# A change to a kernel

A Trainium2 kernel in Tile. Each change is traced through the code before it is run; then its result is given, and at the end why.

## The inputs

From the reference program:

~~~python
D_MODEL = 1024
BATCH = 1
SEQ = 256
DEPTH = 1
HEAD_DIM = 64
GRID_W = 64
NA_HEADS = 8
NA_WIN_ROWS = 8
NA_WIN_COLS = 16
NA_QCOL_BLOCK = 16
NA_KCOL_BLOCK = NA_QCOL_BLOCK + NA_WIN_COLS
DIL_CONFIGS = ((128, 1), (512, 4), (2048, 16))
DIL_HEADS_PER_GROUP = 4
DIL_N_GROUPS = len(DIL_CONFIGS)
DIL_QBLOCK = 64
ROT_DIM = HEAD_DIM // 4
ROPE_THETA = 500000.0
NA_WIDTH = NA_HEADS * HEAD_DIM
DIL_WIDTH = DIL_N_GROUPS * DIL_HEADS_PER_GROUP * HEAD_DIM
DIL_OUT_WIDTH = DIL_HEADS_PER_GROUP * HEAD_DIM
IN_WIDTH = 3 * NA_WIDTH + 3 * DIL_WIDTH + 2 * D_MODEL
PEER_HEADS = 8
PEER_NKEYS = 128
PEER_NEXPERTS = PEER_NKEYS * PEER_NKEYS
PEER_QDIM = 256
PEER_TOPK = 16
PEER_CHUNK = 256
PLE_DIM = 256
RMS_EPS = 1e-6
CHUNK = 64
Q_BLOCK = 128
MIX_WIDTH = D_MODEL
POOL_WIDTH = MIX_WIDTH // 2
POOL_WINDOWS = (2, 4, 8, 16)
POOL_GROUPS = len(POOL_WINDOWS)
POOL_GROUP_DIM = POOL_WIDTH // POOL_GROUPS
ATTN_WIDTH = MIX_WIDTH - POOL_WIDTH
DIFF_HEAD_DIM = 64
D_FF = 2816
EPS = 1e-6
def setup_inputs(seed=0):
    out = dict(first_inputs(seed))
    for name, value in second_inputs(seed + 1).items():
        if name != "x":
            out[name + "_2"] = value
    return out
def setup_inputs(seed=0):
    import zlib
    import numpy as np
    out = dict(_drawn_inputs(seed))
    spreads = {}
    factors = {'qk_norm_na': 3.072,
     'qk_norm_dil': 3.832,
     'norm_ple': 5.058,
     'lambda_q1_2': 2.919,
     'conv_b_2': 5.147,
     'pool_scale_2': 2.752,
     'attn_norm_g_2': 3.005,
     'norm_ffn_g_2': 3.534}
    for name, (base, spread) in spreads.items():
        noise = np.random.default_rng([zlib.crc32(name.encode()), seed]).standard_normal(out[name].shape)
        drawn = base * np.exp(spread * noise) if base else spread * noise
        out[name] = jnp.asarray(drawn.astype(out[name].dtype))
    for name, factor in factors.items():
        out[name] = (out[name] * factor).astype(out[name].dtype)
    return out
~~~

## The kernel

This version passes the check below. Parts that the changes do not touch are left out, as marked.

~~~python
from contextlib import ExitStack, contextmanager
import numpy as np
import concourse.bass as bass
import concourse.tile as tile
from concourse import mybir
from concourse._compat import with_exitstack
F32 = mybir.dt.float32
F32R = mybir.dt.float32r
F16 = mybir.dt.float16
BF = mybir.dt.bfloat16
I32 = mybir.dt.int32
U32 = mybir.dt.uint32
AF = mybir.ActivationFunctionType
OP = mybir.AluOpType
AX = mybir.AxisListType
PSUM = bass.MemoryType.PSUM
P = 128
S = 256
D = 1024
KD = D // P
EPS = 1e-6
NEG = -1.0e30
NKEY = 128
TOPK = 16
NROUTE = 48
NFIRST = 112
TAIL = 2
LJ = 1
TPLE = 3
TMIX = 3
RP = 2
PA = 2
PB = 2
PC = 0
PD = 1
PE_ = 2
PF = 1
# ... lines 38 to 41 left out
DP = 1
ROWAT = 1
DSQ = ((0, 0),)
EARLY = 4
HOOK = 3
ROW2 = 2
KORDER = (0, 2, 1, 3, 4, 6, 5, 7)
WARM = 8
QSTEP = 2
USTEP = 1
STEPS = (2, 1, 2)
WIDTH = (3, 6)
MIX_ORDER = (4, 5, 6, 0, 1, 2, 3, 7)
GSCALE = 16384.0
NPAIR = 22
G_MIX, G_FFN, G_PLE, G_MIX2, G_FFN2 = 0, 8, 16, 24, 32
QK_NA, QK_DIL, P_SCALE, A_GAIN, CONV_W, CONV_B = 40, 42, 44, 48, 52, 184
N_SMALL = 228
C_ID, C_BONE, C_INVF = 0, 128, 256
N_CONST = 257
ROW = [TOPK // (r + 1) for r in range(TOPK)]
OFF = [sum(ROW[:r]) for r in range(TOPK)]
NCAND = sum(ROW)
class HL:
    def __init__(self, hi, lo):
        self.hi, self.lo = hi, lo
    def __getitem__(self, i):
        return HL(self.hi[i], self.lo[i])
class Stream:
    def __init__(self, ctx, tc, nc, units, raw_bufs=4, part_bufs=3):
        self.tc, self.nc, self.units = tc, nc, units
        self.raw_bufs, self.ahead = raw_bufs, part_bufs - 1
        self.raw_pool = ctx.enter_context(tc.tile_pool(name="wraw", bufs=raw_bufs))
        self.part_pools = [ctx.enter_context(tc.tile_pool(name="wpart", bufs=part_bufs))]
        self.raw, self.part = {}, {}
        self.product = None
        self.loaded = self.split_to = self.used = 0
    def extend(self, ctx, bufs):
        self.part_pools.append(ctx.enter_context(self.tc.tile_pool(name="wpart2", bufs=bufs)))
        self.ahead += bufs
    def pieces(self, i, w):
        return [slice(0, w)] if i else [slice(0, w // 2), slice(w // 2, w)]
    def load(self, n):
        while self.loaded < min(n, len(self.units)):
            src = self.units[self.loaded]
            w = src.shape[1]
            r = self.raw_pool.tile([P, 1024], F32, name="wr", tag="wr")
            for c in self.pieces(self.loaded, w):
                self.nc.sync.dma_start(r[:, c], src[:, c])
            self.raw[self.loaded] = (r, w)
            self.loaded += 1
    def split(self, n):
        while self.split_to < min(n, len(self.units)):
            i = self.split_to
            self.load(i + 1)
            r, w = self.raw.pop(i)
            pool = self.part_pools[i % len(self.part_pools)]
            hi = pool.tile([P, 1024], F32R, name="wh", tag="wh")
            lo = pool.tile([P, 1024], F32R, name="wl", tag="wl")
            for c in self.pieces(i, w):
                self.last = [self.nc.scalar.activation(hi[:, c], r[:, c], AF.Copy).ins,
                             self.nc.vector.tensor_tensor(lo[:, c], r[:, c], hi[:, c].bitcast(F32), op=OP.subtract).ins]
            self.part[i] = HL(hi, lo)
            self.split_to += 1
            self.load(self.split_to + self.raw_bufs)
    @contextmanager
    def first(self):
        with ExitStack() as order:
            for e in self.last + ([] if self.product is None else [self.product]):
                order.enter_context(self.tc.issue_after(e))
            yield
    def get(self, ahead=None):
        i = self.used
        self.split(i + 1 + (self.ahead if ahead is None else ahead))
        self.used += 1
        return self.part.pop(i)
class Background:
    def __init__(self, stream):
        self.stream = stream
        self.jobs = []
        self.width = 1
    def add(self, gen):
        self.jobs.append(gen)
    def step(self, n=1):
        for _ in range(n):
            done = []
            for job in self.jobs[:self.width]:
                try:
                    with self.stream.first():
                        next(job)
                except StopIteration:
                    done.append(job)
            self.jobs = [j for j in self.jobs if j not in done]
    def drain(self):
        while self.jobs:
            self.step()
class Order:
    def __init__(self, tc, nc):
        self.tc, self.nc = tc, nc
        self.engines = [e.engine for e in (nc.tensor, nc.vector, nc.scalar)]
        self.start = self.stop = None
        self.last = {}
    def edge(self, after, before):
        info = mybir.DependencyInfo(mybir.DependencyClass.NoSync, mybir.DependencyReason.DATA)
        self.tc.add_manual_dep(after, before.name, info, reason="order")
    def in_turn(self, ins):
        for i, j in zip(ins, ins[1:]):
            self.edge(j.ins, i.ins)
    def begin(self):
        self.close()
        self.start, self.last = len(self.nc.cur_bb.bb.instructions), {}
    def end(self):
        if self.start is None:
            return
        for i in self.nc.cur_bb.bb.instructions[self.start:]:
            if i.engine in self.engines:
                if i.engine in self.last:
                    self.edge(i, self.last[i.engine])
                self.last[i.engine] = i
        self.start, self.stop = None, len(self.nc.cur_bb.bb.instructions)
    def close(self):
        if self.stop is None:
            return
        for i in self.nc.cur_bb.bb.instructions[self.stop:]:
            if i.engine in self.last and i.engine in self.engines[1:]:
                self.edge(i, self.last[i.engine])
        self.stop = None
def pause(n):
    for _ in range(n):
        yield
def run(gen):
    for _ in gen:
        pass
@with_exitstack
def block_kernel(ctx, tc, nc, a, out, dbg=None):
    TT, TS, STT, ACT = nc.vector.tensor_tensor, nc.vector.tensor_scalar, nc.vector.scalar_tensor_tensor, nc.scalar.activation
    MM = nc.tensor.matmul
    def debug(name, ap):
        if dbg is not None and name in dbg:
            nc.sync.dma_start(dbg[name], ap)
    cst = ctx.enter_context(tc.tile_pool(name="cst", bufs=1))
    keep = ctx.enter_context(tc.tile_pool(name="keep", bufs=1))
    pmm = ctx.enter_context(tc.tile_pool(name="pmm", bufs=2, space=PSUM))
    ptr = ctx.enter_context(tc.tile_pool(name="ptr", bufs=2, space=PSUM))
    def even(pool, shape, name, dtype=F32, bufs=None):
        t = pool.tile([P, 512 // (4 if dtype in (F32, U32) else 2)], dtype, name=name, **({} if bufs is None else {"bufs": bufs}))
        n = int(np.prod(shape))
        v = t[:, :n]
        if len(shape) > 1:
            v = v.rearrange("p (a b) -> p a b", a=shape[0])
        return v
    x = keep.tile([P, 2, D], F32, name="x")
    def load_x(n):
        for t in range(2):
            c = slice(n * 512, (n + 1) * 512)
            nc.sync.dma_start(x[:, t, c], a["x"][t][:, c])
    ident = cst.tile([P, P], F32, name="ident")
    nc.scalar.dma_start(ident, a["con"][:, :P])
    load_x(0)
    small = cst.tile([P, N_SMALL], F32, name="small")
    nc.scalar.dma_start(small, a["small"])
    nc.scalar.preload_act_table_set("natural_log_exp_and_others")
    eps = cst.tile([P, 1], F32, name="eps")
    nc.vector.memset(eps, EPS)
    ones = cst.tile([P, P], F32, name="ones")
    nc.vector.memset(ones, 1.0)
    p = ptr.tile([P, P], F32, name="warm", tag="mm")
    for i in range(WARM):
        nc.tensor.matmul(p, lhsT=ones, rhs=ones, start=True, stop=True)
    mhalf = cst.tile([P, 2], F32, name="mhalf")
    nc.vector.memset(mhalf, -0.5)
    identb = cst.tile([P, P], BF, name="identb")
    nc.vector.tensor_copy(identb, ident)
    sums = cst.tile([P, 8], F32, name="sums")
    cst.tile([P, 32], F32, name="room")
# ... lines 217 to 234 left out
    for g in range(NPAIR):
        units += [a["w_up"][g], a["w_up"][NPAIR + g]]
        if g > 2:
            units.append(a["w_down"][g - 3])
    units += [a["w_down"][g] for g in range(NPAIR - 3, NPAIR)]
    st = Stream(ctx, tc, nc, units, raw_bufs=4, part_bufs=3)
    st.load(1)
    load_x(1)
    st.load(4)
    bg = Background(st)
    order = Order(tc, nc)
    hT = HL(keep.tile([P, KD, S], F32R, name="h_hi"), keep.tile([P, KD, S], F32R, name="h_lo"))
    def mm3(o, l, r, start, stop):
        MM(o, lhsT=l.hi, rhs=r.hi, start=start, stop=False)
        MM(o, lhsT=l.hi, rhs=r.lo, start=False, stop=False)
        st.product = MM(o, lhsT=l.lo, rhs=r.hi, start=False, stop=stop).ins
    def split(dst, src):
        ins = ACT(dst.hi, src, AF.Copy)
        TT(dst.lo, src, dst.hi.bitcast(F32), op=OP.subtract)
        return ins
    def even_odd(ap):
        return ap.rearrange("p (t n) -> p n t", t=2)
    def in_order(ap):
        return ap.rearrange("p (n t) -> p n t", t=2)
    def rms_rstd(pool, small_pool=None):
        if small_pool is not None or isinstance(pool, type):
            own = small_pool or pool
            ss, rstd = own.tile([P, 2, 2], F32, name="ss"), own.tile([P, 2], F32, name="rstd")
        else:
            ss, rstd = even(pool, (2, 2), "ss"), even(pool, (2,), "rstd")
        for n in range(2):
            for t in range(2):
                junk = pool.tile([P, 512], BF, name=f"junk{int((n, t) in DSQ)}", bufs=1)
                c = slice(n * 512, (n + 1) * 512)
                if (n, t) in DSQ:
                    STT(junk, x[:, t, c], 1.0 / D, x[:, t, c], op0=OP.mult, op1=OP.mult, accum_out=ss[:, n, t:t + 1])
                else:
                    ACT(junk, x[:, t, c], AF.Square, scale=1.0 / 32, accum_out=ss[:, n, t:t + 1])
        STT(ss[:, 0, :], ss[:, 0, :], EPS, ss[:, 1, :], op0=OP.add, op1=OP.add)
        order.end()
        nc.gpsimd.tensor_tensor(rstd, ss[:, 0, :], mhalf, op=OP.pow)
        return rstd
    class Norm:
        def __init__(self, g0, ordered=False, second=None):
            self.g0, self.ordered, self.tiles, self.second = g0, ordered, {}, second
        def transposes(self, t, n):
            for k2 in (2 * n, 2 * n + 1):
                if k2 not in self.tiles:
                    if self.second is None and k2 >= 2:
                        p = pacc.tile([P, 512], F32, name=f"acc{2 * (k2 - 2)}")
                    else:
                        p = (ptr if k2 < 2 else self.second).tile([P, 512], F32, name="tr", tag="mm")
                    self.tiles[k2] = p.rearrange("p (j s) -> p j s", j=2)
                for j in range(2):
                    k = 2 * k2 + j
                    nc.tensor.transpose(self.tiles[k2][:, j, t * P:(t + 1) * P], x[:, t, k * P:(k + 1) * P], ident)
        def evacuate(self, n, part=slice(0, 4)):
            for k in KORDER[4 * n:4 * n + 4][part]:
                g = small[:, self.g0 + k:self.g0 + k + 1]
                src, dst = self.tiles[k // 2][:, k % 2, :], hT[:, k, :]
                if self.ordered:
                    src, dst = even_odd(src), HL(in_order(dst.hi), in_order(dst.lo))
                ACT(dst.hi, src, AF.Identity, scale=g)
                STT(dst.lo, src, g, dst.hi.bitcast(F32), op0=OP.mult, op1=OP.subtract)
        def rest(self):
            self.transposes(1, 1)
            self.evacuate(1)
    def token_row(pool, rstd, ordered=False):
        dg = pool.tile([P, 2, P], F32, name="dg", bufs=1)
        for t in range(2):
            TS(dg[:, t, :], ident, rstd[:, t:t + 1], None, op0=OP.mult)
        p = ptr.tile([P, S], F32, name="row", tag="mm")
        MM(p, lhsT=ones, rhs=dg, start=True, stop=True)
        row = pool.tile([P, S], F32, name="row", bufs=1)
        if ordered:
            ACT(in_order(row), even_odd(p), AF.Copy)
        else:
            ACT(row, p, AF.Copy)
        return row
    def rescale(pool, row, dst, bufs=2):
        for k in range(0, KD, 2):
            r = pool.tile([P, 2, S], F32, name="rsc", bufs=bufs)
            TT(r, hT.hi[:, k:k + 2, :].bitcast(F32), hT.lo[:, k:k + 2, :].bitcast(F32), op=OP.add)
            TT(r, r, row[:, None, :].to_broadcast([P, 2, S]), op=OP.mult)
            split(dst[:, k:k + 2, :], r)
            yield
    def feature_unit(o, w, rhs, half=None):
        for i, k in enumerate(KORDER):
            if i == HOOK and half is not None:
                half()
            mm3(o, w[:, k * P:(k + 1) * P], rhs[:, k, :], i == 0, i == KD - 1)
    def new_acc():
        return [pacc.tile([P, 512], F32, name=f"acc{i}") for i in range(4)]
    def token_unit(acc, w, lhs, k, first, last):
        for t in range(2):
            for n in range(2):
                mm3(acc[2 * t + n], lhs[:, k, t * P:(t + 1) * P], w[:, n * 512:(n + 1) * 512], first, last)
    def finish(acc, lhs_k, add, norm=None, tokens_first=False):
        if norm is not None:
            order.begin()
        ws = [st.get(len(lhs_k) - 1 - i) for i in range(len(lhs_k))]
        quarters = [(t, n) for t in range(2) for n in range(2)] if tokens_first else [(t, n) for n in range(2) for t in range(2)]
        for b, (t, n) in enumerate(quarters):
            for i, w in enumerate(ws):
                l, k = lhs_k[i]
                mm3(acc[2 * t + n], l[:, k, t * P:(t + 1) * P], w[:, n * 512:(n + 1) * 512], False, i == len(ws) - 1)
            add(t, n)
            if len(st.part_pools) > 1:
                st.split(st.used + max(1, b))
            elif b in (1, 3):
                st.split(st.used + b // 2 + 1)
            if norm is not None and b:
                if b == 3:
                    norm.evacuate(0, slice(EARLY, 4))
                norm.transposes(*quarters[b - 1])
                if b == 2:
                    norm.evacuate(0, slice(0, EARLY))
    def token_stage(acc, lhs, ks, add, norm, then={}, tail=None):
        tail = tail or TAIL
        for i, k in enumerate(ks[:-tail]):
            token_unit(acc, st.get(0 if i in then and not i else None), lhs, k, i == 0, False)
            if i in then:
                then[i]()
        finish(acc, [(lhs, k) for k in ks[-tail:]], add, norm)
    def add_to_x(acc):
        def add(t, n):
            c = slice(n * 512, (n + 1) * 512)
            TT(x[:, t, c], x[:, t, c], acc[2 * t + n], op=OP.add)
        return add
    with ExitStack() as ph:
        big = ph.enter_context(tc.tile_pool(name="b1", bufs=1))
        norm = Norm(G_MIX, second=ptr)
        for n in range(2):
            for t in range(2):
                if (t, n) != (1, 1):
                    norm.transposes(t, n)
            if n == 0:
                norm.evacuate(0)
        bones = big.tile([P, P], F32R, name="bones")
        rot = big.tile([P, 2, S], F32, name="rot")
        nc.sync.dma_start(rot, a["rot"])
        mask = big.tile([P, 2, 512], BF, name="mask")
        with tc.tile_pool(name="mraw", bufs=1) as nr:
            mraw = nr.tile([P, 1024], F32, name="mraw")
            nc.sync.dma_start(mraw, a["dil_mask"])
            nc.vector.tensor_copy(mask.rearrange("p a b -> p (a b)"), mraw)
            raw = nr.tile([P, P], F32, name="bones_raw")
            nc.sync.dma_start(raw, a["con"][:, C_BONE:C_BONE + P])
            ACT(bones, raw, AF.Copy)
        tiny = ph.enter_context(tc.tile_pool(name="t1", bufs=2))
        tiny.tile([P, 24], F32, name="room")
        wk = ph.enter_context(tc.tile_pool(name="w1", bufs=2))
        qkd = big.tile([P, 2, 6, S], F32, name="qkd")
        qka = big.tile([P, 2, 4, S], F32, name="qka")
        vv = big.tile([P, 2, 1280], F32, name="vv")
        gates = big.tile([P, 16, S], F32, name="gates")
        o_na = HL(big.tile([P, 4, S], F32R, name="ona_h"), big.tile([P, 4, S], F32R, name="ona_l"))
        o_dil = HL(big.tile([P, 2, S], F32R, name="odil_h"), big.tile([P, 2, S], F32R, name="odil_l"))
        banks = ExitStack()
        psc = banks.enter_context(tc.tile_pool(name="psc", bufs=2, space=PSUM))
        def head_norm(raw, sq, dst, g0, rope):
            ss = ptr.tile([P, 2, S], F32, name="tr", tag="mm")
            MM(ss, lhsT=bones, rhs=sq.hi, start=True, stop=False)
            MM(ss, lhsT=bones, rhs=sq.lo, start=False, stop=True)
            yield
            rs = wk.tile([P, 2, S], F32, name="rs")
            ACT(rs, ss, AF.Ln, scale=1.0 / 64, bias=eps)
            ACT(rs, rs, AF.Exp, scale=-0.5)
            qn = wk.tile([P, 2, S], F32, name="qn") if rope else dst
            for w in range(2):
                STT(qn[:, w, :], raw[:, w, :], small[:, g0 + w:g0 + w + 1], rs[:, w, :], op0=OP.mult, op1=OP.mult)
            yield
            if rope:
                r2 = wk.tile([P, 2, S], F32, name="r2")
                nc.vector.stream_shuffle(r2, qn, [i + 8 if i < 8 else i - 8 if i < 16 else i for i in range(32)])
                TT(qn, qn, rot[:, 0:1, :].to_broadcast([P, 2, S]), op=OP.mult)
                TT(r2, r2, rot[:, 1:2, :].to_broadcast([P, 2, S]), op=OP.mult)
                TT(dst, qn, r2, op=OP.add)
        def scores():
            return psc.tile([P, 1024], F32, name="sc")
        def dilated(cj):
            yield from pause(PA)
            both = [scores() for _ in range(2)]
            ins = []
            for qt in range(2):
                for sc in both:
                    ins.append(MM(sc[:, qt * 512:(qt + 1) * 512], lhsT=identb, rhs=mask[:, qt, :], start=True, stop=False))
            for qt in range(2):
                q = slice(qt * P, (qt + 1) * P)
                for g in range(3):
                    for h, sc in enumerate(both):
                        row = slice(64 * h, 64 * h + 64)
                        o = sc[:, qt * 512:(qt + 1) * 512]
                        o, keys = (o[:, :S], slice(0, S)) if g == 0 else (o[:, (g + 1) * P:(g + 2) * P], q)
                        ins.append(MM(o, lhsT=qkd[row, 0, 2 * g + cj, q], rhs=qkd[row, 1, 2 * g + cj, keys], start=False, stop=g == 2))
            order.in_turn(ins)
            yield
            rest = [dilated_rest(2 * cj + h, sc) for h, sc in enumerate(both)]
            for job in rest:
                bg.add(job)
                next(job)
        def dilated_rest(j, sc):
            po, cj = 64 * (j % 2), j // 2
            row = slice(po, po + 64)
            mx = tiny.tile([P, 8], F32, name="mx")
            nc.vector.tensor_reduce(mx[:, 0:2], sc.rearrange("p (a b) -> p a b", a=2), axis=AX.X, op=OP.max)
            TS(mx[:, 2:4], mx[:, 0:2], -0.125, None, op0=OP.mult)
            pr = wk.tile([P, 2, 512], F32, name="pr", tag="pr")
            for qt in range(2):
                ACT(pr[:, qt, :], sc[:, qt * 512:(qt + 1) * 512], AF.Exp, scale=0.125, bias=mx[:, 2 + qt:3 + qt], accum_out=mx[:, 4 + qt:5 + qt])
            nc.vector.reciprocal(mx[:, 6:8], mx[:, 4:6])
            for qt in range(2):
                TS(pr[:, qt, :], pr[:, qt, :], mx[:, 6 + qt:7 + qt], None, op0=OP.mult)
            yield from pause(1 + PB)
            pT = wk.tile([P, 4, S], F32, name="pT", tag="pT")
            for qt in range(2):
                p = ptr.tile([P, 4, P], F32, name="tr", tag="mm")
                for i in range(4):
                    nc.tensor.transpose(p[:, i, :], pr[:, qt, i * P:(i + 1) * P], ident)
                yield
                ACT(pT[:, :, qt * P:(qt + 1) * P], p, AF.Copy)
            yield from pause(PC)
            pv = ptr.tile([P, S], F32, name="pv", tag="mm")
            c = 512 + j * 64
            for kt in range(2):
                MM(pv[row, :], lhsT=vv[:, kt, c:c + 64], rhs=pT[:, kt, :], start=kt == 0, stop=False)
            for g in (1, 2):
                for t in range(2):
                    q = slice(t * P, (t + 1) * P)
                    MM(pv[row, q], lhsT=vv[:, t, c + g * S:c + g * S + 64], rhs=pT[:, g + 1, q], start=False, stop=g == 2 and t == 1)
            yield
            split(HL(o_dil.hi[row, cj, :], o_dil.lo[row, cj, :]), pv[row, :])
        def neighbourhood(hp):
            bias = wk.tile([P, 4, S], F32, name="pr", tag="pr")
            nc.sync.dma_start(bias, a["na_bias"][hp])
            yield
            yield from pause(PD)
            sc = scores()
            ins = []
            for qt in range(2):
                for hh in range(2):
                    i, po = 2 * hh + qt, 64 * hh
                    ins.append(MM(sc[:, i * S:(i + 1) * S], lhsT=qka[po:po + 64, 0, hp, qt * P:(qt + 1) * P],
                                  rhs=qka[po:po + 64, 1, hp, :], start=True, stop=True))
            order.in_turn(ins)
            yield
            pr = bias.rearrange("p a b -> p (a b)")
            STT(pr, sc, 0.125, pr, op0=OP.mult, op1=OP.add)
            mx = tiny.tile([P, 12], F32, name="mxn")
            nc.vector.tensor_reduce(mx[:, 0:4], pr.rearrange("p (a b) -> p a b", a=4), axis=AX.X, op=OP.max, negate=True)
            for i in range(4):
                ACT(pr[:, i * S:(i + 1) * S], pr[:, i * S:(i + 1) * S], AF.Exp, bias=mx[:, i:i + 1], accum_out=mx[:, 4 + i:5 + i])
            nc.vector.reciprocal(mx[:, 8:12], mx[:, 4:8])
            for i in range(4):
                TS(pr[:, i * S:(i + 1) * S], pr[:, i * S:(i + 1) * S], mx[:, 8 + i:9 + i], None, op0=OP.mult)
            yield from pause(1 + PE_)
            pT = wk.tile([P, 2, 2, S], F32, name="pTn", tag="pT")
            for hh in range(2):
                for qt in range(2):
                    p = ptr.tile([P, 2, P], F32, name="trn", tag="mm")
                    for kt in range(2):
                        c = (2 * hh + qt) * S + kt * P
                        nc.tensor.transpose(p[:, kt, :], pr[:, c:c + P], ident)
                    yield
                    ACT(pT[:, hh, :, qt * P:(qt + 1) * P], p, AF.Copy)
            yield from pause(PF)
            pv = ptr.tile([P, S], F32, name="pvn", tag="mm")
            for hh in range(2):
                for kt in range(2):
                    c = (2 * hp + hh) * 64
                    MM(pv[64 * hh:64 * hh + 64, :], lhsT=vv[:, kt, c:c + 64], rhs=pT[:, hh, kt, :], start=kt == 0, stop=kt == 1)
            yield
            neighbourhood.last = split(o_na[:, hp, :], pv)
        hP = mT = HL(big.tile([P, KD, S], F32R, name="hp_h"), big.tile([P, KD, S], F32R, name="hp_l"))
        for i, (c, n) in enumerate(((512, 512), (1024, 256), (0, 512))):
            ps = scores()
            per = 1024 // n
            for kk in range(KD // per):
                w = st.get(None if i or kk else 0)
                for kw in range(per):
                    k, cw = per * kk + kw, slice(kw * n, (kw + 1) * n)
                    for t in range(2):
                        mm3(ps[:, t * 512:t * 512 + n], hT[:, k, t * P:(t + 1) * P], w[:, cw], k == 0, k == 7)
                if i == 0 and kk == 0:
                    norm.rest()
                if i == 0 and kk == 1:
                    rstd = rms_rstd(wk, tiny)
            for t in range(2):
                ACT(vv[:, t, c:c + n], ps[:, t * 512:t * 512 + n], AF.Identity, scale=rstd[:, t:t + 1])
            if i == 0:
                run(rescale(wk, token_row(wk, rstd), hP))
        def heads(raw, sq, dst, g0, rope, jobs):
            yield from head_norm(raw, sq, dst, g0, rope)
            for job in jobs:
                bg.add(job)
        bg.width = WIDTH[0]
        late = ()
        for i in range(10):
            ps = pmm.tile([P, 2, S], F32, name="mm", tag="mm")
            for j in range(2):
                feature_unit(ps[:, j, :], st.get(), hP)
                if j == LJ:
                    run(late)
                bg.step(STEPS[0])
            raw = wk.tile([P, 2, S], F32, name="raw", bufs=3)
            ACT(raw, ps, AF.Copy)
            sf = wk.tile([P, 2, S], F32, name="sf")
            ACT(sf, ps, AF.Square)
            sq = HL(wk.tile([P, 2, S], F32R, name="sq_h"), wk.tile([P, 2, S], F32R, name="sq_l"))
            split(sq, sf)
            if i < 6:
                cj, g = divmod(i, 3)
                jobs = [dilated(cj)] if g == 2 else []
                late = heads(raw, sq, qkd[:, :, 2 * g + cj, :], QK_DIL, True, jobs)
            else:
                late = heads(raw, sq, qka[:, :, i - 6, :], QK_NA, False, [neighbourhood(i - 6)])
        for i in range(8):
            ps = pmm.tile([P, 2, S], F32, name="mm", tag="mm")
            for j in range(2):
                feature_unit(ps[:, j, :], st.get(), hP)
                if i == 0 and j == LJ:
                    run(late)
                bg.step(STEPS[1])
            ACT(gates[:, 2 * i:2 * i + 2, :], ps, AF.Copy)
        bg.drain()
        banks.close()
        banks = ExitStack()
        pacc = banks.enter_context(tc.tile_pool(name="pacc", bufs=1, space=PSUM))
        with tc.issue_after(neighbourhood.last.ins):
            for i in range(4):
                ACT(gates[:, i::4, :], gates[:, i::4, :], AF.Sigmoid)
        def branch(c):
            w = st.get()
            ps = pmm.tile([P, 2, S], F32, name="mm", tag="mm")
            for k in range(4):
                mm3(ps[:, 0, :], w[:, k * P:(k + 1) * P], o_na[:, k, :], k == 0, k == 3)
            for k in range(2):
                mm3(ps[:, 1, :], w[:, (4 + k) * P:(5 + k) * P], o_dil[:, k, :], k == 0, k == 1)
            m = wk.tile([P, 2, S], F32, name="mg")
            TT(m, ps, gates[:, c::8, :], op=OP.mult)
            ms = wk.tile([P, S], F32, name="ms")
            TT(ms, m[:, 0, :], m[:, 1, :], op=OP.add)
            split(mT[:, c, :], ms)
        acc = new_acc()
        for k in range(TAIL):
            branch(k)
        for k in range(KD - TAIL):
            branch(k + TAIL)
            token_unit(acc, st.get(), mT, k, k == 0, False)
        norm = Norm(G_FFN)
        finish(acc, [(mT, k) for k in range(KD - TAIL, KD)], add_to_x(acc), norm)
        debug("x1", x)
    with ExitStack() as ph:
        big = ph.enter_context(tc.tile_pool(name="b2", bufs=1))
        wk = ph.enter_context(tc.tile_pool(name="w2", bufs=2))
        G = big.tile([P, NFIRST, S], F32, name="G")
        sel = big.tile([P, S // 4, 4, 4], F16, name="sel")
        iota2 = big.tile([P, NKEY, 2], F16, name="iota2")
# ... lines 593 to 595 left out
        def scratch(n, shape=None, dtype=F32):
            v = work[:, used[0]:used[0] + n]
            used[0] += n
            if dtype != F32:
                v = v.bitcast(dtype)
            if shape is not None:
                names = "abcd"[:len(shape)]
                v = v.rearrange(f"p ({' '.join(names)}) -> p {' '.join(names)}", **dict(zip(names, shape)))
            return v
        class Scratch:
            @staticmethod
            def tile(shape, dtype, name, bufs=1):
                return scratch(int(np.prod(shape[1:])) // (2 if dtype == BF else 1), tuple(shape[1:]) if len(shape) > 2 else None, dtype)
# ... lines 609 to 617 left out
        sc = scratch(128, (8, TOPK))
# ... lines 619 to 629 left out
        def top16(src, vals, idx):
            nc.vector.max(vals[:, 0:8], src)
            nc.vector.max_index(idx[:, 0:8], vals[:, 0:8], src)
            nc.vector.match_replace(src, vals[:, 0:8], src, -3.0e38)
            nc.vector.max(vals[:, 8:16], src)
            nc.vector.max_index(idx[:, 8:16], vals[:, 8:16], src)
        def lists(i):
            for t in range(2):
                for j in range(2):
                    yield
                    top16(sS[t][:, 2 * i + j, :], vs[t][:, i, j, :], ixs[t][:, i, j, :])
        def scores(i):
            p = ptr.tile([P, 2, 2, NKEY], F32, name="trs", tag="mm")
            for t in range(2):
                for j in range(2):
                    MM(p[:, t, j, :], lhsT=qT[:, 2 * i + j, t * P:(t + 1) * P], rhs=kT[:, j, :], start=True, stop=True)
            for t in range(2):
                ACT(sS[t][:, 2 * i:2 * i + 2, :], p[:, t], AF.Identity, scale=rstd[:, t:t + 1])
            bg.add(lists(i))
        normed = ExitStack()
        hp = normed.enter_context(tc.tile_pool(name="hp", bufs=1))
        hP = HL(hp.tile([P, KD, S], F32R, name="hp_h"), hp.tile([P, KD, S], F32R, name="hp_l"))
        bg.width = 1
        for i in range(8):
            ps = pmm.tile([P, 2, S], F32, name="mm", tag="mm")
# ... lines 655 to 671 left out
        def tree(m, out):
            for n in (8, 4, 2):
                TT(m[:, :, :n], m[:, :, :n], m[:, :, n:2 * n], op=OP.add)
            TT(out, m[:, :, 0], m[:, :, 1], op=OP.add)
        def routing(t):
# ... lines 677 to 717 left out
            p = ptr.tile([P, 2, P], F16, name="tri", tag="mm")
            for i in range(2):
                nc.tensor.transpose(p[:, i, :], ids[:, i].rearrange("p k h -> p (k h)"), identh)
            pg = ptr.tile([P, P], F32, name="trr", tag="mm")
# ... lines 722 to 729 left out
        def gate_group(g, n):
            sl = slice(4 * g, 4 * g + 4)
            o = wk.tile([P, 4, 2, NKEY, 2], F16, name="onehot", tag="act")
# ... lines 733 to 737 left out
            p = ptr.tile([P, 4, NKEY], F32, name="trg", tag="mm")
# ... lines 739 to 748 left out
        def slot(i):
            return G[:, i, :] if i < NFIRST else G2[:, i - NFIRST, :]
        done = 0
        for i in range(NKEY):
            ps = pacc.tile([P, 512], F32, name=f"acc{i % 6 - 2}") if i % 6 > 1 else pmm.tile([P, 512], F32, name="mm", tag="mm")
# ... lines 754 to 762 left out
            if i == 7:
                normed.close()
                G2 = ph.enter_context(tc.tile_pool(name="G2", bufs=1)).tile([P, NKEY - NFIRST, S], F32, name="G2")
            n = 4 * done
            if n:
                ge = wk.tile([P, S], F32, name="ge")
# ... lines 769 to 781 left out
        held = []
        for i in range(NKEY):
            if i % 2 == 0:
                av = wk.tile([P, 2, 2, S], F32R, name="av", tag="act")
# ... lines 786 to 791 left out
        norm = Norm(G_PLE, second=pmm)
# ... lines 793 to 796 left out
    tab = tables.enter_context(tc.tile_pool(name="tables", bufs=1))
    trig = tab.tile([P, 2, S], F32, name="trig")
# ... lines 799 to 802 left out
    band = tab.tile([P, 4, 2, S], F32, name="band")
    pw = tab.tile([P, 4, P], F32, name="pw")
    def make_tables():
        invf = even(tab, (1,), "invf")
        nc.sync.dma_start(invf, a["con"][:, C_INVF:])
        posi = tab.tile([P, S], I32, name="posi")
        nc.sync.dma_start(posi, a["positions"].partition_broadcast(P))
        ang = tab.tile([P, S], F32, name="ang")
        nc.vector.tensor_copy(ang, posi)
        TS(ang, ang, invf, None, op0=OP.mult)
        rnd = tab.tile([P, S], F32, name="rnd")
        TS(rnd, ang, float(np.float32(1.0 / (2.0 * np.pi))), None, op0=OP.mult)
        TS(rnd, rnd, 12582912.0, None, op0=OP.add)
        TS(rnd, rnd, -12582912.0, None, op0=OP.add)
        rest = 2.0 * np.pi
# ... lines 818 to 821 left out
        wrap = tab.tile([P, S], F32, name="wrap")
# ... lines 823 to 829 left out
        lamr = tab.tile([P, 4, 64], F32, name="lamr")
# ... lines 831 to 837 left out
        cm = tab.tile([P, P], F32, name="cm")
# ... lines 839 to 844 left out
    with ExitStack() as ph:
        big = ph.enter_context(tc.tile_pool(name="b3", bufs=1))
        wk = ph.enter_context(tc.tile_pool(name="w3", bufs=2))
        pp = big.tile([P, 4, 512], F32, name="pp")
        def embed():
            praw = big.tile([P, 2, S], F32, name="praw")
            nc.sync.dma_start(praw, a["p"])
            pT = HL(big.tile([P, 2, S], F32R, name="p_h"), big.tile([P, 2, S], F32R, name="p_l"))
            split(pT, praw)
            wp = [st.get(1), st.get(1)]
            for i in range(4):
                t, n = divmod(i, 2)
                ps = pmm.tile([P, 512], F32, name="pp", tag="mm")
                for k in range(2):
                    mm3(ps, pT[:, k, t * P:(t + 1) * P], wp[k][:, n * 512:(n + 1) * 512], k == 0, k == 1)
                ACT(pp[:, i, :], ps, AF.Copy)
        acc = new_acc()
        sg = big.tile([P, 4, 512], F32, name="sg")
        rstd = None
        def begin():
            nonlocal rstd
            order.end()
            norm.rest()
            rstd = rms_rstd(wk)
            make_tables()
        def add(t, n):
            i, c = 2 * t + n, slice(n * 512, (n + 1) * 512)
            ACT(sg[:, i, :], acc[i], AF.Sigmoid, scale=rstd[:, t:t + 1])
            TT(sg[:, i, :], sg[:, i, :], pp[:, i, :], op=OP.mult)
            TT(x[:, t, c], x[:, t, c], sg[:, i, :], op=OP.add)
# ... lines 875 to 877 left out
    with ExitStack() as ph:
        big = ph.enter_context(tc.tile_pool(name="b4", bufs=1))
        wk = ph.enter_context(tc.tile_pool(name="w4", bufs=2))
        qk = big.tile([P, 2, 4, S], F32, name="qk")
        vp = big.tile([P, 2, 2, 512], F32, name="vp")
        mix = HL(big.tile([P, KD, S], F32R, name="mx_h"), big.tile([P, KD, S], F32R, name="mx_l"))
        def rope(raw, dst):
            r2 = wk.tile([P, 2, S], F32, name="r2")
            nc.vector.stream_shuffle(r2, raw, [i ^ 16 for i in range(32)])
            r1 = wk.tile([P, 2, S], F32, name="r1")
            TT(r1, raw, trig[:, 0:1, :].to_broadcast([P, 2, S]), op=OP.mult)
            TT(r2, r2, trig[:, 1:2, :].to_broadcast([P, 2, S]), op=OP.mult)
            TT(dst, r1, r2, op=OP.add)
        def differential(h):
            yield from pause(D0)
            base = psc.tile([P, 2, 512], F32, name="sc")
# ... lines 894 to 906 left out
            for qt in range(2):
# ... lines 908 to 912 left out
                pr = wk.tile([P, 2, e], F32, name=f"prd{qt}")
# ... lines 914 to 921 left out
            p = ptr.tile([P, 3, P], F32, name="tra", tag="mm")
# ... lines 923 to 926 left out
            aT = wk.tile([P, 3, P], F32, name="aT")
            ACT(aT, p, AF.Copy)
            yield from pause(1 + D2)
            po_ = ptr.tile([P, 2, P], F32, name="tro", tag="mm")
# ... lines 931 to 936 left out
            on = wk.tile([P, 2, P], F32, name="on")
# ... lines 938 to 944 left out
            p = ptr.tile([P, S], F32, name="trx", tag="mm")
# ... lines 946 to 948 left out
            of = wk.tile([P, S], F32, name="of")
            TS(even_odd(of), in_order(p), small[:, A_GAIN + h:A_GAIN + h + 1], 1.0 - lam_init, op0=OP.mult, op1=OP.mult)
            split(mix[:, 4 + h, :], of)
        def pooling(g):
            p = ptr.tile([P, S], F32, name="trp", tag="mm")
# ... lines 954 to 956 left out
            dT = wk.tile([P, S], F32, name="dT")
            ACT(dT, p, AF.Copy)
            yield from pause(1 + DP)
            p = ptr.tile([P, S], F32, name="trq", tag="mm")
            MM(p, lhsT=pw[:, g, :], rhs=dT, start=True, stop=True)
            yield
            of = wk.tile([P, S], F32, name="of")
            TS(of, p, small[:, P_SCALE + g:P_SCALE + g + 1], None, op0=OP.mult)
            split(mix[:, g, :], of)
        def token_block(then={}):
            ps = pmm.tile([P, 2, S], F32, name="mm", tag="mm")
# ... lines 968 to 981 left out
        def to_values(which, c, ps):
            for t in range(2):
                ACT(vp[:, which, t, c * S:(c + 1) * S], ps[:, t, :], AF.Identity, scale=rstd[:, t:t + 1])
        def begin2():
            nonlocal rstd
            norm2.rest()
            rstd = rms_rstd(wk)
        def rows2():
            nonlocal rstd
            row = token_row(wk, rstd, True)
            p = ptr.tile([P, 2, P], F32, name="trr", tag="mm")
            for t in range(2):
                nc.tensor.transpose(p[:, t, :], row[:, t * P:(t + 1) * P], ident)
            rstd = even(wk, (2,), "rstdn")
            nc.vector.tensor_copy(rstd, p[:, :, 0])
            TT(trig, trig, row[:, None, :].to_broadcast([P, 2, S]), op=OP.mult)
        bg.width = WIDTH[1]
# ... lines 999 to 1001 left out
        psc = banks.enter_context(tc.tile_pool(name="psc", bufs=2, space=PSUM))
# ... lines 1003 to 1005 left out
        for h in range(4):
            ps = pmm.tile([P, 2, S], F32, name="mm", tag="mm")
# ... lines 1008 to 1010 left out
            raw = wk.tile([P, 2, S], F32, name="raw", bufs=3)
# ... lines 1012 to 1023 left out
        pacc = banks.enter_context(tc.tile_pool(name="pacc", bufs=1, space=PSUM))
        debug("mix", mix.hi.bitcast(F32))
        acc = new_acc()
        norm = Norm(G_FFN2, ordered=True)
        token_stage(acc, mix, MIX_ORDER, add_to_x(acc), norm, tail=TMIX)
        debug("x4", x)
    tables.close()
    with ExitStack() as ph:
        big = ph.enter_context(tc.tile_pool(name="b5", bufs=1))
        wk = ph.enter_context(tc.tile_pool(name="w5", bufs=2))
        fg = big.tile([P, D], F32, name="fg")
        nc.sync.dma_start(fg, a["final_g"].partition_broadcast(P))
        acc = new_acc()
        def up(j, g):
            ps = (ptr if j else pmm).tile([P, 1, S], F32, name="up", tag="mm")
            first = g == 0 and j == 0
            feature_unit(ps[:, 0, :], st.get(0 if first else None), hT, norm.rest if first else None)
            return ps[:, 0, :]
        def gated(g, pair):
            ys = []
            for j, ps in enumerate(pair):
                ct = j * NPAIR + g
                taps = [small[:, CONV_W + 3 * ct + i:CONV_W + 3 * ct + i + 1] for i in range(3)]
                u = wk.tile([P, S], F32, name=f"u{j}")
                TT(u, ps, row, op=OP.mult)
                y = wk.tile([P, S], F32, name=f"y{j}")
# ... lines 1050 to 1053 left out
            sl = wk.tile([P, S], F32, name="sl")
            ACT(sl, ys[0], AF.Silu)
            sm = wk.tile([P, S], F32, name="sm")
            TT(even_odd(sm), in_order(sl), in_order(ys[1]), op=OP.mult)
            f = HL(wk.tile([P, 1, S], F32R, name="f_h", bufs=4), wk.tile([P, 1, S], F32R, name="f_l", bufs=4))
# ... lines 1059 to 1076 left out
        held = [(f, 0) for f in fs[NPAIR - TAIL:]]
        order.close()
        ss = even(big, (2, 2), "ss_out")
        rstd = even(big, (2,), "rstd_out")
        ys = [wk.tile([P, D], F32, name="yo") for _ in range(2)]
        def add(t, n):
            add_to_x(acc)(t, n)
            c = slice(n * 512, (n + 1) * 512)
            junk = wk.tile([P, 512], BF, name="junk")
            ACT(junk, x[:, t, c], AF.Square, scale=1.0 / 32, accum_out=ss[:, t, n:n + 1])
            TT(ys[t][:, c], x[:, t, c], fg[:, c], op=OP.mult)
            if n == 0:
                return
            TS(ss[:, t, 0:1], ss[:, t, 0:1], ss[:, t, 1:2], EPS, op0=OP.add, op1=OP.add)
            nc.gpsimd.tensor_tensor(rstd[:, t:t + 1], ss[:, t, 0:1], mhalf[:, 0:1], op=OP.pow)
            for i in range(2) if t else ():
                TS(ys[i][:, :512], ys[i][:, :512], rstd[:, i:i + 1], None, op0=OP.mult)
                ACT(ys[i][:, 512:], ys[i][:, 512:], AF.Identity, scale=rstd[:, i:i + 1])
                for c in (slice(0, 512), slice(512, D)):
                    nc.sync.dma_start(out[i][:, c], ys[i][:, c])
        finish(acc, held, add, tokens_first=True)
        debug("x5", x)
    banks.close()
EVEN_ODD = np.concatenate([np.arange(0, S, 2), np.arange(1, S, 2)])
ROPE = np.tile(np.concatenate([np.arange(16) + o for o in (0, 32, 16, 48)]), 2)
def _cols(w):
    k, n = w.shape
    return w.reshape(k // P, P, n // P, P).transpose(2, 1, 0, 3).reshape(n // P, P, k)
def _blocks(w, c=S):
    n, k = w.shape[1], 1024 // c
    return w.reshape(KD // k, k, P, n // c, c).transpose(3, 0, 2, 1, 4).reshape(n // c * (KD // k), P, k * c)
def _per_partition(v):
    return np.asarray(v).reshape(-1, P).T
# ... lines 1110 to 1144 left out
    row, col = np.divmod(np.arange(S), 64)
# ... lines 1146 to 1166 left out
    rot = np.zeros((P, 2, S), np.float32)
# ... lines 1168 to 1180 left out
def kernel(**inputs):
    import concourse.bacc as bacc
    from concourse.bass_utils import run_bass_kernel_spmd
    arrays = _arrays(inputs)
    nc = bacc.Bacc("TRN2", target_bir_lowering=False, num_devices=1)
    a = {n: nc.dram_tensor(f"in_{n}_dram", v.shape, mybir.dt.from_np(v.dtype), kind="ExternalInput").ap() for n, v in arrays.items()}
    out = nc.dram_tensor("out_0_dram", (2, P, D), F32, kind="ExternalOutput").ap()
    with tile.TileContext(nc) as tc:
        block_kernel(tc, nc, a, out)
    r = run_bass_kernel_spmd(nc, [{f"in_{n}_dram": v for n, v in arrays.items()}], core_ids=[0])
    return r.results[0]["out_0_dram"].transpose(1, 0, 2).reshape(1, S, D)
~~~

## The check

Each version is built for the chip and then run in the instruction-level simulator with its race detector on. The run must end, and the outputs must be finite and agree with the reference within bounds. A version can fail by a data race, a semaphore race, a deadlock, NaN or inf, wrong values, a read of memory that it has not written, or a refusal by the build. The simulator fills memory that was never written with NaN and refuses most reads of bytes that still belong to an earlier tile. Tile gives a tile its slot at its first write; tiles of one tag take their slots in the order in which the code first writes them, while other ready work may be reordered; a deadlock over slots is found when the kernel is built.

## Change 1, to the kernel above

~~~diff
--- before.py
+++ after.py
@@ -29,7 +29,7 @@
 TPLE = 3
 TMIX = 3
 RP = 2
-PA = 2
+PA = 4
 PB = 2
 PC = 0
 PD = 1
@@ -47,6 +47,7 @@
 ROW2 = 2
 KORDER = (0, 2, 1, 3, 4, 6, 5, 7)
 WARM = 8
+FILL = 5
 QSTEP = 2
 USTEP = 1
 STEPS = (2, 1, 2)
@@ -80,7 +81,7 @@
         self.part_pools.append(ctx.enter_context(self.tc.tile_pool(name="wpart2", bufs=bufs)))
         self.ahead += bufs
     def pieces(self, i, w):
-        return [slice(0, w)] if i else [slice(0, w // 2), slice(w // 2, w)]
+        return [slice(0, w)] if i > 1 else [slice(0, w // 2), slice(w // 2, w)]
     def load(self, n):
         while self.loaded < min(n, len(self.units)):
             src = self.units[self.loaded]
@@ -238,7 +239,7 @@
             units.append(a["w_down"][g - 3])
     units += [a["w_down"][g] for g in range(NPAIR - 3, NPAIR)]
     st = Stream(ctx, tc, nc, units, raw_bufs=4, part_bufs=3)
-    st.load(1)
+    st.load(2)
     load_x(1)
     st.load(4)
     bg = Background(st)
@@ -277,6 +278,7 @@
     class Norm:
         def __init__(self, g0, ordered=False, second=None):
             self.g0, self.ordered, self.tiles, self.second = g0, ordered, {}, second
+            self.last = {}
         def transposes(self, t, n):
             for k2 in (2 * n, 2 * n + 1):
                 if k2 not in self.tiles:
@@ -287,7 +289,7 @@
                     self.tiles[k2] = p.rearrange("p (j s) -> p j s", j=2)
                 for j in range(2):
                     k = 2 * k2 + j
-                    nc.tensor.transpose(self.tiles[k2][:, j, t * P:(t + 1) * P], x[:, t, k * P:(k + 1) * P], ident)
+                    self.last[n] = nc.tensor.transpose(self.tiles[k2][:, j, t * P:(t + 1) * P], x[:, t, k * P:(k + 1) * P], ident)
         def evacuate(self, n, part=slice(0, 4)):
             for k in KORDER[4 * n:4 * n + 4][part]:
                 g = small[:, self.g0 + k:self.g0 + k + 1]
@@ -372,13 +374,12 @@
                 norm.evacuate(0)
         bones = big.tile([P, P], F32R, name="bones")
         rot = big.tile([P, 2, S], F32, name="rot")
-        nc.sync.dma_start(rot, a["rot"])
         mask = big.tile([P, 2, 512], BF, name="mask")
-        with tc.tile_pool(name="mraw", bufs=1) as nr:
-            mraw = nr.tile([P, 1024], F32, name="mraw")
+        def constants():
+            mraw, raw = gates[:, 0:4, :].rearrange("p a b -> p (a b)"), gates[:, 4, :P]
+            nc.sync.dma_start(rot, a["rot"])
             nc.sync.dma_start(mraw, a["dil_mask"])
             nc.vector.tensor_copy(mask.rearrange("p a b -> p (a b)"), mraw)
-            raw = nr.tile([P, P], F32, name="bones_raw")
             nc.sync.dma_start(raw, a["con"][:, C_BONE:C_BONE + P])
             ACT(bones, raw, AF.Copy)
         tiny = ph.enter_context(tc.tile_pool(name="t1", bufs=2))
@@ -392,6 +393,8 @@
         o_dil = HL(big.tile([P, 2, S], F32R, name="odil_h"), big.tile([P, 2, S], F32R, name="odil_l"))
         banks = ExitStack()
         psc = banks.enter_context(tc.tile_pool(name="psc", bufs=2, space=PSUM))
+        p = psc.tile([P, 1024], F32, name="sc")
+        order.in_turn([norm.last[0]] + [nc.tensor.matmul(p[:, :P], lhsT=ones, rhs=ones, start=True, stop=True) for _ in range(FILL)])
         def head_norm(raw, sq, dst, g0, rope):
             ss = ptr.tile([P, 2, S], F32, name="tr", tag="mm")
             MM(ss, lhsT=bones, rhs=sq.hi, start=True, stop=False)
@@ -429,41 +432,37 @@
                         ins.append(MM(o, lhsT=qkd[row, 0, 2 * g + cj, q], rhs=qkd[row, 1, 2 * g + cj, keys], start=False, stop=g == 2))
             order.in_turn(ins)
             yield
-            rest = [dilated_rest(2 * cj + h, sc) for h, sc in enumerate(both)]
-            for job in rest:
-                bg.add(job)
-                next(job)
-        def dilated_rest(j, sc):
-            po, cj = 64 * (j % 2), j // 2
-            row = slice(po, po + 64)
-            mx = tiny.tile([P, 8], F32, name="mx")
-            nc.vector.tensor_reduce(mx[:, 0:2], sc.rearrange("p (a b) -> p a b", a=2), axis=AX.X, op=OP.max)
-            TS(mx[:, 2:4], mx[:, 0:2], -0.125, None, op0=OP.mult)
-            pr = wk.tile([P, 2, 512], F32, name="pr", tag="pr")
-            for qt in range(2):
-                ACT(pr[:, qt, :], sc[:, qt * 512:(qt + 1) * 512], AF.Exp, scale=0.125, bias=mx[:, 2 + qt:3 + qt], accum_out=mx[:, 4 + qt:5 + qt])
-            nc.vector.reciprocal(mx[:, 6:8], mx[:, 4:6])
-            for qt in range(2):
-                TS(pr[:, qt, :], pr[:, qt, :], mx[:, 6 + qt:7 + qt], None, op0=OP.mult)
+            prs = []
+            for sc in both:
+                mx = tiny.tile([P, 8], F32, name="mx")
+                nc.vector.tensor_reduce(mx[:, 0:2], sc.rearrange("p (a b) -> p a b", a=2), axis=AX.X, op=OP.max)
+                TS(mx[:, 2:4], mx[:, 0:2], -0.125, None, op0=OP.mult)
+                pr = wk.tile([P, 2, 512], F32, name="pr", tag="pr")
+                for qt in range(2):
+                    ACT(pr[:, qt, :], sc[:, qt * 512:(qt + 1) * 512], AF.Exp, scale=0.125, bias=mx[:, 2 + qt:3 + qt], accum_out=mx[:, 4 + qt:5 + qt])
+                nc.vector.reciprocal(mx[:, 6:8], mx[:, 4:6])
+                for qt in range(2):
+                    TS(pr[:, qt, :], pr[:, qt, :], mx[:, 6 + qt:7 + qt], None, op0=OP.mult)
+                prs.append(pr)
             yield from pause(1 + PB)
-            pT = wk.tile([P, 4, S], F32, name="pT", tag="pT")
-            for qt in range(2):
-                p = ptr.tile([P, 4, P], F32, name="tr", tag="mm")
-                for i in range(4):
-                    nc.tensor.transpose(p[:, i, :], pr[:, qt, i * P:(i + 1) * P], ident)
-                yield
-                ACT(pT[:, :, qt * P:(qt + 1) * P], p, AF.Copy)
-            yield from pause(PC)
+            pTs = [wk.tile([P, 4, S], F32, name="pT", tag="pT") for _ in prs]
+            for pr, pT in zip(prs, pTs):
+                for qt in range(2):
+                    p = ptr.tile([P, 4, P], F32, name="tr", tag="mm")
+                    for i in range(4):
+                        nc.tensor.transpose(p[:, i, :], pr[:, qt, i * P:(i + 1) * P], ident)
+                    yield
+                    ACT(pT[:, :, qt * P:(qt + 1) * P], p, AF.Copy)
+            yield from pause(1 + PC)
             pv = ptr.tile([P, S], F32, name="pv", tag="mm")
-            c = 512 + j * 64
-            for kt in range(2):
-                MM(pv[row, :], lhsT=vv[:, kt, c:c + 64], rhs=pT[:, kt, :], start=kt == 0, stop=False)
-            for g in (1, 2):
-                for t in range(2):
-                    q = slice(t * P, (t + 1) * P)
-                    MM(pv[row, q], lhsT=vv[:, t, c + g * S:c + g * S + 64], rhs=pT[:, g + 1, q], start=False, stop=g == 2 and t == 1)
-            yield
-            split(HL(o_dil.hi[row, cj, :], o_dil.lo[row, cj, :]), pv[row, :])
+            ins = []
+            for i, (g, kt, q) in enumerate([(0, 0, slice(0, S)), (0, 1, slice(0, S))] + [(g, t, slice(t * P, (t + 1) * P)) for g in (1, 2) for t in range(2)]):
+                for h, pT in enumerate(pTs):
+                    c = 512 + (2 * cj + h) * 64 + g * S
+                    ins.append(MM(pv[64 * h:64 * h + 64, q], lhsT=vv[:, kt, c:c + 64], rhs=pT[:, g + 1 if g else kt, q], start=i == 0, stop=i == 5))
+            order.in_turn(ins)
+            yield
+            split(o_dil[:, cj, :], pv)
         def neighbourhood(hp):
             bias = wk.tile([P, 4, S], F32, name="pr", tag="pr")
             nc.sync.dma_start(bias, a["na_bias"][hp])
@@ -499,10 +498,12 @@
                     ACT(pT[:, hh, :, qt * P:(qt + 1) * P], p, AF.Copy)
             yield from pause(PF)
             pv = ptr.tile([P, S], F32, name="pvn", tag="mm")
-            for hh in range(2):
-                for kt in range(2):
+            ins = []
+            for kt in range(2):
+                for hh in range(2):
                     c = (2 * hp + hh) * 64
-                    MM(pv[64 * hh:64 * hh + 64, :], lhsT=vv[:, kt, c:c + 64], rhs=pT[:, hh, kt, :], start=kt == 0, stop=kt == 1)
+                    ins.append(MM(pv[64 * hh:64 * hh + 64, :], lhsT=vv[:, kt, c:c + 64], rhs=pT[:, hh, kt, :], start=kt == 0, stop=kt == 1))
+            order.in_turn(ins)
             yield
             neighbourhood.last = split(o_na[:, hp, :], pv)
         hP = mT = HL(big.tile([P, KD, S], F32R, name="hp_h"), big.tile([P, KD, S], F32R, name="hp_l"))
@@ -519,10 +520,12 @@
                     norm.rest()
                 if i == 0 and kk == 1:
                     rstd = rms_rstd(wk, tiny)
+                if i == 0 and kk == 2:
+                    constants()
+                if i == 1 and kk == 0:
+                    run(rescale(wk, token_row(wk, rstd), hP))
             for t in range(2):
                 ACT(vv[:, t, c:c + n], ps[:, t * 512:t * 512 + n], AF.Identity, scale=rstd[:, t:t + 1])
-            if i == 0:
-                run(rescale(wk, token_row(wk, rstd), hP))
         def heads(raw, sq, dst, g0, rope, jobs):
             yield from head_norm(raw, sq, dst, g0, rope)
             for job in jobs:
~~~

### Trace

1. Hunks in order.
- `PA` 2→4: two more yields at the head of `dilated`.
- `FILL = 5`: new constant.
- `pieces`: unit 1 is also loaded and split in halves (tags `wr`, `wh`, `wl`).
- `st.load(2)` before `load_x(1)`: SP queue order.
- `Norm.last[n]`: records the last transpose.
- `constants()`: `rot`, `mask` and `bones` are loaded later, `mask` and `bones` staged in `gates[:, 0:5]`; pool `mraw` is gone.
- A new `psc` tile `sc` takes five filler matmuls.
- `dilated_rest` is merged into `dilated`: tags `mx`, `pr`, `pT`, `mm`; one `pv` for both heads.
- `neighbourhood`: the `pv` loops are swapped and chained.
- The values loop calls `constants()` at (0,2) and `rescale` at (1,0).

2. Stream. With w=1024, units 0 and 1 give `0:512` and `512:1024` in both `load` and `split`, so every byte read was loaded. `load(2)` followed by `load(4)` fills the four `wr` slots exactly.

3. Filler. The output `p[:, :P]` is 128 fp32 columns in one bank, with SBUF fp32 `ones`, written earlier by `memset`. `start=True` on each reads nothing. The default tag is described as the variable name, and the kernel relies on `name=` for sharing (`acc{i}`, `junk…`), so `name="sc"` shares the two `sc` slots. PSUM stays at pmm 2 + ptr 2 + psc 4 = 8 banks. The tile has no reader and frees after the fifth matmul. `norm.last[0]` is the k=3 transpose of `transposes(1, 0)`. The later transposes (0,1) need `ptr` slots freed by `evacuate(0)`, which depends only on those first transposes, so the chain forms no cycle.

4. `constants()`. `gates` is assigned before the call, so the closure resolves. `gates[:, 0:4, :]` is 4×256 = 1024 contiguous floats, as `mraw` was. `gates[:, 4, :P]` is [128,128]. The DMAs write these bytes before `tensor_copy` and `ACT` read them. The later `ACT(gates[:, 2 * i:2 * i + 2, :], ps, AF.Copy)` overwrites them within the same tile, where Tile tracks the dependency. `bones` and `rot` are first read in `head_norm`, `mask` in `dilated`, all traced after (0,2). No tile is added to SBUF.

5. Moved `rescale`. `rstd` is set at (0,1). For i=1, n=256, per=4, so kk runs 0..1 and (1,0) exists. `hT` is complete after `norm.rest()` at (0,0). `hP` is first read in the head loop. `token_row` takes a `ptr` slot after both evacuations have freed them.

6. Dilated `pv` indices. For cj=0, h=0, i=0: c=512, `pT[:, 0, 0:256]`. For i=1: kt=1, `pT[:, 1]`. For i=2: g=1, t=0, c=768, `pT[:, 2, 0:128]`. For cj=1, h=1, i=5: c=512+192+512=1216, ending at 1280, `pT[:, 3, 128:256]`. These equal the old operands.

7. Do two interleaved groups in one bank clear each other's bits? The Trainium skill, PSUM — Partial Sum Buffer, states that a first matmul clears the bank only on the quadrants it writes, and that groups in different quadrants are independent. Head 0 writes partitions 0–63, head 1 writes 64–127. Each i=0 matmul covers columns 0:256 with `start=True`, and the rest add. Both contract over 128 rows, so they differ in column tile and not in row tile, which that page allows in one bank. `split(o_dil[:, cj, :], pv)` reads all 128 partitions, all written. `neighbourhood` has the same shape, with `start=kt == 0` per half.

8. Schedule. Step number s counts `bg.step` rounds. Trip i has steps 4i+1, 4i+2 after j=0 and 4i+3, 4i+4 after `run(late)`. `dilated(0)` is added at i=3, first advanced at s=15. `dilated(1)` starts at s=27. `neighbourhood(0)`, `(1)`, `(2)` are added before s=31, 35, 39. After s=40 each unit gives one step; `neighbourhood(3)` is added before s=42. The width is 3.

9. `dilated` by call number. Calls 1–4 pause. Call 5 issues scores and call 6 both softmaxes (prA, prB). Calls 7–8 pause. Call 9 issues transposes A0. Call 10: copy A0, transposes A1. Call 11: copy A1, transposes B0. Call 12: copy B0, transposes B1. Call 13: copy B1. Call 14: `pv` matmuls. Call 15: split. `dilated(0)` spans s=15–29, `dilated(1)` s=27–41.

10. `neighbourhood` by call. Call 1: bias DMA. Call 3: scores. Call 4: softmax. Calls 7–10: transposes. Calls 8–11: copies. Call 12: `pv`. Call 13: split. N0 spans 31–43. N1 spans 35–47, since the list at 35 is D1, N0, N1. N2 is fourth at 39 and starts at s=42, after D1 ends at 41. N3 starts at 44.

11. Tag `pr`, two slots. The write order is bias0 (s=31), prA and prB of D1 (s=32), bias1 (s=35). D0's pair was last read at s=26. bias0 and prA take the slots. prB needs one of them freed: prA after transposes A1 (s=36), or bias0 after N0's last transposes (s=40). prB's Exp is traced before those instructions but depends on them through the slot.

12. Can prA be freed without prB? Transposes A0 and A1 need prA and `ptr` slots. Tag `mm` of `ptr` from s=35 runs: `ss` (`run(late)` at i=8), A0 (35), A1 (36), B0 (37), N0a (37). `ss` is read by the Ln, which does not depend on prB. A0 and A1 get slots, and prA frees. The edges of `stream.first()` point from job instructions to stream instructions only. prB's stalled Exp blocks no stream work by dependency, and other ready work may pass it.

13. Tag `sc`. D1 takes both slots at s=31. N0's scores (s=33) need one. scA frees after prA's Exps, which have a slot, so N0's softmax proceeds. scB frees once prB has its slot. N1's scores (s=37) follow.

14. Tags `pT` and `mm` together; both have two slots, handed out in first-write order. First writes to `pT`: pTA (s=36), pTB (s=38), pTn0 (s=38, N0 call 8). pTA and pTB are both read last by `pv` at s=40, so pTn0's first copy must follow D1's `pv` matmuls. The `mm` order is: B0 (37), N0a (37), B1 (38), N0b (38), `ss` (39), N0c (39), then at s=40 D1's `pv`, then N0d. N0a is freed only by `ACT(pT[:, hh, :, qt * P:(qt + 1) * P], p, AF.Copy)` into pTn0, and N0b likewise. B0 frees by its copy into pTB, B1 takes that slot and frees it, and N0b takes it. N0a and N0b now hold both `ptr` slots. `ss`, N0c and `pv` queue behind them. `pv` needs an `mm` slot, those slots need pTn0, and pTn0 needs `pv` to free pTA or pTB. The cycle is closed.

15. Check of step 14's counts. N0's call 1 is s=31, so call 7 is s=37. Calls 2, 4, 5, 6 end at `pause(PD)` and `pause(3)`, call 3 at the yield after the scores. D1's call 9 is s=35 and call 14 is s=40, with `pause(1 + PC)` consuming call 13. Formerly head A's `pv` needed only its own `pT` and released it early.

16. Weighing. Steps 2–7 and 11–13 close. The cycle in step 14 follows from trace order alone, and Tile fixes first-write order per tag, so it holds on every schedule. The forecast is a deadlock over `ptr` and `pT` slots, found at build.

Verdict before the run: it deadlocks (chance of passing: 7 in 100).

### Result

The version deadlocked.

~~~text
DeadlockException: Deadlock detected!
Tile pTn_1360 (needed by I-1375, InstActivation from kernel.py::498) is waiting for a slot of tag 'pT' of pool 'w1' (bufs=2); all of that tag's slots are held by pT_1300, pT_1301.
Tile tr_1421 (needed by I-1422, InstMatmult from kernel.py::400) is waiting for a slot of tag 'mm' of pool 'ptr' (bufs=2); all of that tag's slots are held by trn_1361, trn_1376.
Tile pr_1544 (needed by I-1545, InstDMACopy from kernel.py::468) is waiting for a slot of tag 'pr' (without tag= or offset=, a tile's tag is its name) of pool 'w1' (bufs=2); all of that tag's slots are held by pr_1186, pr_1307.
Tile wh_2126 (needed by I-2128, InstActivation from kernel.py::103) is waiting for a slot of tag 'wh' (without tag= or offset=, a tile's tag is its name) of pool 'wpart' (bufs=3); all of that tag's slots are held by wh_2015, wh_2050, wh_2095.
Tile wr_2130 (needed by I-2131, InstDMACopy from kernel.py::91) is waiting for a slot of tag 'wr' (without tag= or offset=, a tile's tag is its name) of pool 'wraw' (bufs=4); all of that tag's slots are held by wr_1984, wr_2019, wr_2054, wr_2099.
If the tiles on a line above must be live at the same time, raise bufs= for their tag or give some of them another tag.
  line 1191, in kernel: with tile.TileContext(nc) as tc:
~~~

## Trying a fix

Step 14 already has the cycle: pT_1300 and pT_1301 are the dilated pair held for `pv`, pTn_1360 waits for one, and trn_1361 and trn_1376 hold both `mm` slots. tr_1421 is the `ss` queued in front of `pv`; the `pr`, `wh` and `wr` lines are further waits.

~~~diff
--- before.py
+++ after.py
@@ -438,5 +438,5 @@
                 nc.vector.tensor_reduce(mx[:, 0:2], sc.rearrange("p (a b) -> p a b", a=2), axis=AX.X, op=OP.max)
                 TS(mx[:, 2:4], mx[:, 0:2], -0.125, None, op0=OP.mult)
-                pr = wk.tile([P, 2, 512], F32, name="pr", tag="pr")
+                pr = wk.tile([P, 2, 512], F32, name="prd", tag="pT")
                 for qt in range(2):
                     ACT(pr[:, qt, :], sc[:, qt * 512:(qt + 1) * 512], AF.Exp, scale=0.125, bias=mx[:, 2 + qt:3 + qt], accum_out=mx[:, 4 + qt:5 + qt])
@@ -446,5 +446,5 @@
                 prs.append(pr)
             yield from pause(1 + PB)
-            pTs = [wk.tile([P, 4, S], F32, name="pT", tag="pT") for _ in prs]
+            pTs = [pr.rearrange("p q (k c) -> p q k c", k=4) for pr in prs]
             for pr, pT in zip(prs, pTs):
                 for qt in range(2):
@@ -453,5 +453,5 @@
                         nc.tensor.transpose(p[:, i, :], pr[:, qt, i * P:(i + 1) * P], ident)
                     yield
-                    ACT(pT[:, :, qt * P:(qt + 1) * P], p, AF.Copy)
+                    ACT(pT[:, qt], p, AF.Copy)
             yield from pause(1 + PC)
             pv = ptr.tile([P, S], F32, name="pv", tag="mm")
@@ -460,5 +460,5 @@
                 for h, pT in enumerate(pTs):
                     c = 512 + (2 * cj + h) * 64 + g * S
-                    ins.append(MM(pv[64 * h:64 * h + 64, q], lhsT=vv[:, kt, c:c + 64], rhs=pT[:, g + 1 if g else kt, q], start=i == 0, stop=i == 5))
+                    ins.append(MM(pv[64 * h:64 * h + 64, q], lhsT=vv[:, kt, c:c + 64], rhs=pT[:, kt, g + 1, :] if g else pT[:, :, kt, :], start=i == 0, stop=i == 5))
             order.in_turn(ins)
             yield
@@ -488,5 +488,5 @@
                 TS(pr[:, i * S:(i + 1) * S], pr[:, i * S:(i + 1) * S], mx[:, 8 + i:9 + i], None, op0=OP.mult)
             yield from pause(1 + PE_)
-            pT = wk.tile([P, 2, 2, S], F32, name="pTn", tag="pT")
+            pT = bias.rearrange("p a (k c) -> p a k c", k=2)
             for hh in range(2):
                 for qt in range(2):
@@ -496,5 +496,5 @@
                         nc.tensor.transpose(p[:, kt, :], pr[:, c:c + P], ident)
                     yield
-                    ACT(pT[:, hh, :, qt * P:(qt + 1) * P], p, AF.Copy)
+                    ACT(pT[:, 2 * hh + qt], p, AF.Copy)
             yield from pause(PF)
             pv = ptr.tile([P, S], F32, name="pvn", tag="mm")
@@ -503,5 +503,5 @@
                 for hh in range(2):
                     c = (2 * hp + hh) * 64
-                    ins.append(MM(pv[64 * hh:64 * hh + 64, :], lhsT=vv[:, kt, c:c + 64], rhs=pT[:, hh, kt, :], start=kt == 0, stop=kt == 1))
+                    ins.append(MM(pv[64 * hh:64 * hh + 64, :], lhsT=vv[:, kt, c:c + 64], rhs=pT[:, 2 * hh:2 * hh + 2, kt, :], start=kt == 0, stop=kt == 1))
             order.in_turn(ins)
             yield
~~~

Each transposed quarter is copied over the probabilities it came from, so emptying an `mm` slot asks for no new tile. Dilated work owns both `pT` slots and neighbourhood work both `pr` slots; SBUF stays equal. A `pr` slot now lasts until `pv`, so the fourth bias waits for the second neighbourhood's `pv`, which needs nothing from it. The risks are the strided two-block `rhs` and a hidden race. Chance of passing: 83 in 100.

The patched version passed the check.

The run confirms that the slot cycle is gone and that the strided `rhs` gives right values; it was a simulator pass, with no run on a chip. The patch cures the fault: no job needs a new `w1` tile to empty its transposes. It gives up overlap: a `pr` slot lasts until `pv`, so the third bias also waits, for the first neighbourhood's `pv`. Neither job's in-place hunks were tested alone.

## Why change 1 failed

Slots go out in first-write order (the check's rule), so a tile that frees the holders of one tag must not queue, in another tag, behind tiles that have taken every slot of that other tag and that only those holders' slots can free.

In the original kernel each head had its own job, and the two jobs advanced side by side. Both `pv` tiles of `dilated(1)` were traced at s=35, before the first `trn` tile of `neighbourhood(0)` at s=37. The change moves the joint `pv` to s=40: two rounds from `PA`, two from taking the heads' transposes one after the other, and one from `pause(1 + PC)`.

On a chip. The build stops while the instructions are being ordered, so no program exists and nothing reaches a chip.

The trace in hindsight. Step 14 decided it, and the schedule in steps 8 to 10 recounts correctly. Step 12 is too narrow in "point from job instructions to stream instructions only": `mm3` sets `st.product` to its last matmul, so job matmuls are also ordered behind a main-loop matmul. The message settles step 3's inference that a tile's tag is its name. Step 12's claim that prA frees fits `pr_1186, pr_1307`, likely the biases of `neighbourhood(0)` and `neighbourhood(1)`: `pr_1307` is numbered just after `pT_1301`, so it was traced at s=35, and both prA and prB had freed. The patched version passed, so the check finds no second fault in the lines of change 1 that the patch keeps.

To carry over. When a change makes one generator hold every slot of a tag until a final consumer, number the `bg.step` rounds and check that the consumer's tile in a shared tag such as `mm` is first written before tiles that only a write into the full tag can free have taken every slot of the shared tag.
